# A change to a kernel

A Trainium2 kernel in Tile. Each change is traced through the code before it is run; then its result is given, and at the end why.

## The inputs

From the reference program:

~~~python
D_MODEL = 1024
BATCH = 1
SEQ = 128
DEPTH = 1
DEC_BATCH = 1
DEC_SEQ = 2048
PAST_LEN = 128
GRID_W = 64
EPS = 1e-6
A_WIDTH = D_MODEL // 2
A_HEADS = 4
A_DV = A_WIDTH // A_HEADS
A_KWIDTH = A_WIDTH // 2
A_DK = A_KWIDTH // A_HEADS
A_RANK = 16
A_TAU = 16.0
A_CHUNK = 64
B_WIDTH = D_MODEL // 4
B_KSIZE = 31
C_WIDTH = D_MODEL // 4
C_HEADS = 4
C_HEAD_DIM = C_WIDTH // C_HEADS
C_CHUNK = 128
MIX_WIDTH = A_WIDTH + B_WIDTH + C_WIDTH
D_FF = 4 * D_MODEL
N_MOD = 6
IN_SPLITS = (
    A_KWIDTH,
    2 * A_KWIDTH,
    2 * A_KWIDTH + A_WIDTH,
    2 * A_KWIDTH + 2 * A_WIDTH,
    2 * A_KWIDTH + 2 * A_WIDTH + 2 * A_RANK,
    2 * A_KWIDTH + 2 * A_WIDTH + 2 * A_RANK + 2 * B_WIDTH,
)
IN_WIDTH = 2 * A_KWIDTH + 2 * A_WIDTH + 2 * A_RANK + 2 * B_WIDTH + 2 * C_WIDTH
kernel_name = "hybrid_gla_conformer_gmlp_diffusion_step"
_drawn_inputs = setup_inputs
def setup_inputs(seed: int = 0) -> dict:
    key = jax.random.key(seed)
    ks = jax.random.split(key, 32)
    f32 = jnp.float32
    L = DEPTH
    def nrm(k, shape, scale):
        return jax.random.normal(k, shape, f32) * scale
    return {
        "x_prompt": nrm(ks[0], (BATCH, SEQ, D_MODEL), 1.0),
        "x_sample": nrm(ks[1], (DEC_BATCH, DEC_SEQ, D_MODEL), 1.0),
        "c": nrm(ks[2], (DEC_BATCH, D_MODEL), 1.0),
        "state_gla": nrm(ks[3], (DEC_BATCH, DEPTH, 2, A_HEADS, A_DK, A_DV), 1.0),
        "c_ctx": nrm(ks[4], (D_MODEL,), 1.0),
        "w_mod": nrm(ks[5], (L, D_MODEL, N_MOD * D_MODEL), 0.5 * D_MODEL ** -0.5),
        "b_mod": nrm(ks[6], (L, N_MOD * D_MODEL), 0.05),
        "norm1_g": 1.0 + nrm(ks[7], (L, D_MODEL), 0.05),
        "w_in": nrm(ks[8], (L, D_MODEL, IN_WIDTH), D_MODEL ** -0.5),
        "w_a_gate": nrm(ks[9], (L, 2, A_RANK, A_KWIDTH), A_RANK ** -0.5),
        "b_a_gate": nrm(ks[10], (L, 2, A_KWIDTH), 0.5),
        "a_norm_g": 1.0 + nrm(ks[11], (L, A_DV), 0.05),
        "w_dw": nrm(ks[12], (L, B_KSIZE, 1, B_WIDTH), B_KSIZE ** -0.5),
        "b_ln_g": 1.0 + nrm(ks[13], (L, B_WIDTH), 0.05),
        "b_ln_b": nrm(ks[14], (L, B_WIDTH), 0.05),
        "c_ln_g": 1.0 + nrm(ks[15], (L, C_WIDTH), 0.05),
        "c_ln_b": nrm(ks[16], (L, C_WIDTH), 0.05),
        "w_s": nrm(ks[17], (L, C_HEADS, C_CHUNK, C_CHUNK), C_CHUNK ** -0.5),
        "b_s": 1.0 + nrm(ks[18], (L, C_HEADS, C_CHUNK), 0.1),
        "w_out": nrm(ks[19], (L, MIX_WIDTH, D_MODEL), MIX_WIDTH ** -0.5),
        "norm2_g": 1.0 + nrm(ks[20], (L, D_MODEL), 0.05),
        "w_ff1": nrm(ks[21], (L, D_MODEL, D_FF), D_MODEL ** -0.5),
        "w_ff2": nrm(ks[22], (L, D_FF, D_MODEL), D_FF ** -0.5),
        "final_g": 1.0 + nrm(ks[23], (D_MODEL,), 0.05),
    }
def setup_inputs(seed=0):
    import zlib
    import numpy as np
    out = dict(_drawn_inputs(seed))
    spreads = {}
    factors = {'state_gla': 8.0,
     'a_norm_g': 6.779,
     'b_ln_g': 8.0,
     'b_ln_b': 8.0,
     'c_ln_g': 8.0,
     'c_ln_b': 8.0,
     'b_s': 5.139,
     'norm2_g': 4.658}
    for name, (base, spread) in spreads.items():
        noise = np.random.default_rng([zlib.crc32(name.encode()), seed]).standard_normal(out[name].shape)
        drawn = base * np.exp(spread * noise) if base else spread * noise
        out[name] = __import__('jax').numpy.asarray(drawn.astype(out[name].dtype))
    for name, factor in factors.items():
        out[name] = (out[name] * factor).astype(out[name].dtype)
    return out
~~~

## The kernel

This version passes the check below. Parts that the changes do not touch are left out, as marked.

~~~python
from contextlib import ExitStack
import concourse.bass as bass
import concourse.tile as tile
from concourse import mybir
from concourse.masks import make_identity
from concourse._compat import with_exitstack
F32 = mybir.dt.float32
F32R = mybir.dt.float32r
U32 = mybir.dt.uint32
AF = mybir.ActivationFunctionType
ALU = mybir.AluOpType
AX = mybir.AxisListType
PSUM = bass.MemoryType.PSUM
DRAM = bass.MemoryType.DRAM
P = 128
D = 1024
KD = D // P
NT = 17
NTOK = NT * P
H = 4
DK = 64
DV = 128
CH = 64
W_CONV = 31
PAD = W_CONV // 2
ROW = 64
DFF = 4096
EPS = 1e-6
C_LR = 1536
C_GLU = 1568
C_UV = 2080
GELU_A = 1.0 / 0.044715
GELU_S = 0.7978845608028654 * 0.044715
@with_exitstack
def tile_hybrid(
    ctx: ExitStack,
    tc: tile.TileContext,
    x_prompt, x_sample, c, state_gla, c_ctx, w_mod, b_mod, norm1_g, w_in,
    w_a_gate, b_a_gate, a_norm_g, w_dw, b_ln_g, b_ln_b, c_ln_g, c_ln_b,
    w_s, b_s, w_out, norm2_g, w_ff1, w_ff2, final_g,
    y_prompt, y_sample, new_state,
):
    nc = tc.nc
    V, S, G, T = nc.vector, nc.scalar, nc.gpsimd, nc.tensor
    ld = nc.sync
    st = nc.gpsimd
    def x_rows(t):
        return x_prompt[0] if t == 0 else x_sample[0, (t - 1) * P:t * P, :]
    def y_rows(t):
        return y_prompt[0] if t == 0 else y_sample[0, (t - 1) * P:t * P, :]
    def act(out, in_, func, scale=1.0, bias=0.0, **kw):
        S.activation(out=out, in_=in_, func=func, scale=scale, bias=bias, **kw)
    def stt(out, in0, scalar, in1, op0, op1):
        V.scalar_tensor_tensor(out=out, in0=in0, scalar=scalar, in1=in1, op0=op0, op1=op1)
    dram = ctx.enter_context(tc.tile_pool(name="dram", bufs=1, space=DRAM))
    hT_d = [dram.tile([P, 2, KD, P], F32R, name=f"hT_d{t}") for t in range(NT)]
    qd_d = [dram.tile([P, 512], F32, name=f"qd_d{t}") for t in range(NT)]
    oi_d = [dram.tile([P, 512], F32, name=f"oi_d{t}") for t in range(NT)]
    ss_d = [dram.tile([P, 512], F32, name=f"ss_d{n}") for n in range(2 * NT)]
    mix_d = [dram.tile([P, KD, P], F32, name=f"mix_d{t}") for t in range(NT)]
    x1_d = [dram.tile([P, D], F32, name=f"x1_d{t}") for t in range(NT)]
    mod_d = dram.tile([2, 4096], F32, name="mod_d")
    h2_d = [dram.tile([P, 2, KD, P], F32R, name=f"h2_d{t}") for t in range(NT)]
    const = ctx.enter_context(tc.tile_pool(name="const", bufs=1))
    ident = const.tile([P, P], F32, name="ident")
    make_identity(nc, ident)
    dec = const.tile([P, NT, H, 2], F32, name="dec")
    mhalf = const.tile([P, H], F32, name="mhalf")
    V.memset(mhalf, -0.5)
    S.preload_act_table_set("natural_log_exp_and_others")
    rawp = ctx.enter_context(tc.tile_pool(name="rawp", bufs=1))
    psp = ctx.enter_context(tc.tile_pool(name="psp", bufs=4, space=PSUM))
    def raw():
        return rawp.tile([P, D], F32, tag="raw", name="raw", bufs=3)
    def xp_tile():
        return rawp.tile([P, 1536], F32, tag="xp", name="xp", bufs=3)
    def cacc():
        return rawp.tile([P, D], F32, tag="cacc", name="cacc", bufs=1)
    def zbank():
        return psp.tile([P, 512], F32, tag="z", name="z", bufs=4)
    def gbank():
        return psp.tile([P, 512], F32, tag="g", name="g", bufs=4)
    def rstd_of(out, ss, n, eps=EPS):
        V.tensor_scalar(out, ss, 1.0 / n, eps, op0=ALU.mult, op1=ALU.add)
        G.tensor_tensor(out=out, in0=out, in1=mhalf[:, 0:out.shape[-1]], op=ALU.pow)
    def gelu2(out, ps, tmp):
        act(tmp, ps, AF.Square)
        stt(tmp, tmp, GELU_A, ps, ALU.add, ALU.mult)
        act(tmp, tmp, AF.Tanh, scale=GELU_S)
        stt(out, tmp, 1.0, ps, ALU.add, ALU.mult)
    def fm_cols(pool, vec, n, name):
        t_ = pool.tile([P, n], F32, name=name)
        ld.dma_start(out=t_, in_=vec.rearrange("(k p) -> p k", p=P), allow_slow_non_contiguous=True)
        return t_
    def split(hi, lo, src):
        S.copy(out=hi, in_=src)
        V.tensor_tensor(out=lo, in0=src, in1=hi.bitcast(F32), op=ALU.subtract)
    def mm3(ps, lh, ll, rh, rl, first, last):
        T.matmul(ps, lh, rh, start=first, stop=False)
        T.matmul(ps, lh, rl, start=False, stop=False)
        T.matmul(ps, ll, rh, start=False, stop=last)
    with ExitStack() as p1:
        wp = p1.enter_context(tc.tile_pool(name="wp1", bufs=1))
        cp = p1.enter_context(tc.tile_pool(name="cp1", bufs=1))
        sb = p1.enter_context(tc.tile_pool(name="sb1", bufs=2))
        cs = cp.tile([16, P], F32, name="cs")
        ld.dma_start(out=cs[0:8], in_=c_ctx.rearrange("(k p) -> k p", p=P))
        ld.dma_start(out=cs[8:16], in_=c[0].rearrange("(k p) -> k p", p=P))
        sg0 = cp.tile([16, P], F32, name="sg0")
        act(sg0, cs, AF.Abs)
        act(sg0, sg0, AF.Exp, scale=-1.0)
        act(sg0, sg0, AF.Ln, bias=1.0)
        stt(sg0, cs, 0.0, sg0, ALU.min, ALU.subtract)
        act(sg0, sg0, AF.Exp)
        V.tensor_tensor(out=sg0, in0=sg0, in1=cs, op=ALU.mult)
        pc = gbank()
        T.transpose(pc[:, 0:16], sg0, ident[0:16, 0:16])
        sc = cp.tile([P, 2, KD], F32, name="sc")
        V.tensor_copy(out=sc.rearrange("p c k -> p (c k)"), in_=pc[:, 0:16])
        def prep_load(t):
            xt = xp_tile()[:, 0:D]
            ld.dma_start(out=xt, in_=x_rows(t))
            xn = xp_tile()[:, 0:D]
            ssq = sb.tile([P, 1], F32, name="ssq", bufs=4)
            act(xn, xt, AF.Square, accum_out=ssq)
            rstd_of(ssq, ssq, D)
            V.tensor_scalar(xn, xt, ssq, None, op0=ALU.mult)
            return xn
        xn0 = prep_load(0)
        bm = cp.tile([2, 2 * D], F32, name="bm")
        ld.dma_start(out=bm, in_=b_mod[0:1, 0:2 * D].broadcast_to([2, 2 * D]))
        g1 = fm_cols(cp, norm1_g[0], KD, "g1")
        pm = [zbank() for _ in range(4)]
        for k in range(KD):
            for hf_ in range(2):
                wm = raw()
                ld.dma_start(out=wm, in_=w_mod[0, k * P:(k + 1) * P, hf_ * D:(hf_ + 1) * D])
                for q in range(2):
                    T.matmul(pm[2 * hf_ + q][0:2, :], sc[:, :, k], wm[:, q * 512:(q + 1) * 512],
                             start=k == 0, stop=k == KD - 1)
        for q in range(4):
            V.tensor_tensor(out=bm[:, q * 512:(q + 1) * 512], in0=pm[q][0:2, :], in1=bm[:, q * 512:(q + 1) * 512],
                            op=ALU.add)
        pc = gbank()
        for o in range(16):
            T.transpose(pc[:, 2 * o:2 * o + 2], bm[:, o * P:(o + 1) * P], ident[0:2, 0:2])
        sh1 = cp.tile([P, 2, KD], F32, name="sh1")
        s1 = cp.tile([P, 2, KD], F32, name="s1")
        pcv = pc[:, 0:32].rearrange("p (a k c) -> p a c k", a=2, c=2)
        V.tensor_copy(out=sh1, in_=pcv[:, 0])
        for cd in range(2):
            stt(s1[:, cd, :], pcv[:, 1, cd, :], 1.0, g1, ALU.add, ALU.mult)
        wh, wl = [], []
        rlr = cp.tile([P, KD, 32], F32, name="rlr")
        ld.dma_start(out=rlr, in_=w_in[0, :, C_LR:C_LR + 32].rearrange("(k p) n -> p k n", p=P))
        for k in range(KD):
            rw = raw()
            ld.dma_start(out=rw, in_=w_in[0, k * P:(k + 1) * P, 0:D])
            a_h = wp.tile([P, 1056], F32R, name=f"wh{k}")
            a_l = wp.tile([P, 1056], F32R, name=f"wl{k}")
# ... lines 161 to 166 left out
        wg = cp.tile([P, H, 2, DK], F32R, name="wg")
        wgf = sb.tile([P, H, 2, DK], F32, name="la")
# ... lines 169 to 176 left out
        wgh = sb.tile([P, H, 2, DK], F32R, name="la")
        S.copy(out=wgh, in_=wgf)
        V.tensor_tensor(out=wg, in0=wgf, in1=wgh.bitcast(F32), op=ALU.subtract)
        S.copy(out=wg[0:64], in_=wgh[0:64].bitcast(F32))
        S.copy(out=wg[96:97], in_=wgh[96:97].bitcast(F32))
        tri = [cp.tile([P, P], F32, name=f"tri{z}") for z in range(2)]
        msk = [cp.tile([P, H, CH], F32, name=f"msk{z}") for z in range(2)]
        for z in range(2):
            G.memset(tri[z], 1.0 / 16.0)
            sgn = 1 if z == 0 else -1
            G.affine_select(out=tri[z], in_=tri[z], pattern=[[sgn, P]], compare_op=ALU.is_ge,
                            fill=0.0, base=0, channel_multiplier=-sgn)
# ... lines 189 to 193 left out
        NB = 2
        lrT = [cp.tile([P, P], F32R, name=f"lrT{i}") for i in range(NB)]
        atm = [[cp.tile([P, H, CH], F32, name=f"atm{z}{i}") for i in range(NB)] for z in range(2)]
        abd = [cp.tile([P, H, P], F32, name=f"abd{i}") for i in range(NB)]
# ... lines 198 to 202 left out
        oneh = cp.tile([P, 2, 2], F32, name="oneh")
# ... lines 204 to 207 left out
        def mod_half(b, half):
# ... lines 209 to 224 left out
            if half == 1:
# ... lines 226 to 228 left out
                br = sb.tile([2, 512], F32, name="br", bufs=1)
# ... lines 230 to 232 left out
        def new_ss():
            return sb.tile([P, 512], F32, name="ss", bufs=4)
# ... lines 235 to 238 left out
        def prep(t, xn):
            cd = 0 if t == 0 else 1
            hf = sb.tile([P, KD, P], F32, name="hf", bufs=1)
            hT = sb.tile([P, 2, KD, P], F32R, name="hT", bufs=3)
# ... lines 243 to 256 left out
        for t in range(NT):
# ... lines 258 to 264 left out
            qk = sb.tile([P, 2, H, 2, DK], F32, name="qk", bufs=1)
# ... lines 266 to 278 left out
            lr = sb.tile([P, 32], F32, name="lr")
            v_sb = sb.tile([P, 512], F32, name="v_sb", bufs=2)
# ... lines 281 to 291 left out
            la = sb.tile([P, H, 2, DK], F32, name="la")
# ... lines 293 to 302 left out
            qd = sb.tile([P, H, P], F32, name="qd", bufs=2)
            kd = sb.tile([P, H, P], F32, name="kd", bufs=2)
            ke = sb.tile([P, H, P], F32, name="ke", bufs=1)
            bl = sb.tile([P, H, 2], F32, name="bl")
# ... lines 307 to 324 left out
            for z in range(2):
                pa = gbank().rearrange("p (h t) -> p h t", t=CH)
                zz = slice(z * 64, (z + 1) * 64)
                for h in range(H):
                    for cc in range(2):
                        cs_ = slice(cc * CH, (cc + 1) * CH)
                        T.matmul(pa[cs_, h, :], kd[zz, h, cs_], qd[zz, h, cs_], start=True, stop=True)
                V.copy_predicated(atm[z][i], msk[z].bitcast(U32), pa[:, 0:H, :])
            for cc in range(2):
                cs_ = slice(cc * CH, (cc + 1) * CH)
                G.tensor_tensor(out=abd[i][cs_, :, cs_], in0=atm[0][i][cs_], in1=atm[1][i][cs_], op=ALU.add)
            pk = gbank()
            for h in range(H):
                T.transpose(pk[:, h * P:(h + 1) * P], ke[:, h, :], ident)
            kT = sb.tile([P, 512], F32, name="kT", bufs=1)
            S.copy(out=kT, in_=pk)
            for cc in range(2):
                cs_ = slice(cc * CH, (cc + 1) * CH)
                pd = gbank()
                for h in range(H):
                    hs = slice(h * P, (h + 1) * P)
                    T.matmul(pd[:, hs], kT[cs_, hs], v_sb[cs_, hs], start=True, stop=True)
                n = 2 * t + cc
                nxt = new_ss()
                for h in range(H):
                    hs = slice(h * P, (h + 1) * P)
                    stt(nxt[0:64, hs], s_cur[0:64, hs], dec[0:64, t, h, cc:cc + 1], pd[0:64, hs], ALU.mult, ALU.add)
                if n == 0:
                    ctx_b = sb.tile([P, 512], F32, name="ctxb", bufs=1)
# ... lines 354 to 357 left out
                if n == 1:
                    for h in range(H):
                        hs = slice(h * P, (h + 1) * P)
                        stt(ctx_b[64:128, hs], s_prev[64:128, hs], dec[64:128, 0, h, 0:1], ctx_b[64:128, hs],
                            ALU.mult, ALU.add)
                    st.dma_start(out=new_state[0, 0, 1].rearrange("h k v -> k h v"),
                                 in_=ctx_b[64:128, :].rearrange("k (h v) -> k h v", h=H))
# ... lines 365 to 371 left out
                elif n == 2 * NT - 1:
                    ld.dma_start(out=s_cur[64:128, :].rearrange("k (h v) -> k h v", h=H),
                                 in_=state_gla[0, 0, 1].rearrange("h k v -> k h v"))
                    st.dma_start(out=ss_d[n], in_=s_cur)
                else:
                    s_prev = s_cur
                    s_cur = nxt
# ... lines 379 to 382 left out
            oi = sb.tile([P, 512], F32, name="oi", bufs=1)
            S.copy(out=oi, in_=po)
            st.dma_start(out=oi_d[t], in_=oi)
            if t >= 1:
                mod_half((t - 1) // 2, (t - 1) % 2)
    with ExitStack() as p2:
        wa = p2.enter_context(tc.tile_pool(name="wp2a", bufs=1))
        wb = p2.enter_context(tc.tile_pool(name="wp2b", bufs=1))
        cp = p2.enter_context(tc.tile_pool(name="cp2", bufs=1))
        sb = p2.enter_context(tc.tile_pool(name="sb2", bufs=2))
        wh, wl, gh, gl = [], [], [], []
        for k in range(KD):
            rw = raw()
            ld.dma_start(out=rw, in_=w_in[0, k * P:(k + 1) * P, C_GLU:C_GLU + D])
            a_h = wa.tile([P, D], F32R, name=f"wh2{k}")
            a_l = wa.tile([P, D], F32R, name=f"wl2{k}")
# ... lines 399 to 401 left out
        for k in range(0, KD, 2):
            rw = raw().rearrange("p (k n) -> p k n", k=2)
            ld.dma_start(out=rw, in_=w_in[0, k * P:(k + 2) * P, D:D + 512].rearrange("(k p) n -> p k n", p=P))
            a_h = wb.tile([P, 2, 512], F32R, name=f"gh{k}")
            a_l = wb.tile([P, 2, 512], F32R, name=f"gl{k}")
            split(a_h, a_l, rw)
            gh += [a_h[:, 0], a_h[:, 1]]
            gl += [a_l[:, 0], a_l[:, 1]]
        ang = fm_cols(cp, a_norm_g[0], 1, "ang")
        blg = fm_cols(cp, b_ln_g[0], 2, "blg")
        blb = fm_cols(cp, b_ln_b[0], 2, "blb")
        clg = fm_cols(cp, c_ln_g[0], 2, "clg")
        for v_ in (ang, blg, blb, clg):
            V.tensor_scalar(v_, v_, 0.5, None, op0=ALU.mult)
        wdr = cp.tile([W_CONV, 256], F32, name="wdr")
        ld.dma_start(out=wdr, in_=w_dw[0, :, 0, :])
        wd = cp.tile([P, 2, W_CONV], F32, name="wd")
        for ct in range(2):
            pt = gbank()
            T.transpose(pt[:, 0:W_CONV], wdr[:, ct * P:(ct + 1) * P], ident[0:W_CONV, 0:W_CONV])
            V.tensor_scalar(wd[:, ct, :], pt[:, 0:W_CONV], 0.5, None, op0=ALU.mult)
        wsr = sb.tile([P, H, P], F32, name="sg")
        ld.dma_start(out=wsr, in_=w_s[0].rearrange("h p q -> p h q"))
        wsT = cp.tile([P, H, P], F32, name="wsT")
# ... lines 426 to 428 left out
        V.tensor_copy(out=wsT.rearrange("p h q -> p (h q)"), in_=pt)
        cbr = sb.tile([P, 256], F32, name="cbr", bufs=1)
        ld.dma_start(out=cbr, in_=c_ln_b[0:1, :].broadcast_to([P, 256]))
        bsr = cp.tile([1, H, P], F32, name="bsr")
        ld.dma_start(out=bsr, in_=b_s[0:1])
        one1 = cp.tile([1, 64], F32, name="one1")
        V.memset(one1, 1.0)
        tcn = cp.tile([P, 2, P], F32, name="tcn")
        pt = gbank()
        for h in range(H):
            o_ = pt[(h % 2) * 64:(h % 2 + 1) * 64, (h // 2) * P:(h // 2 + 1) * P]
            T.matmul(o_, cbr[:, h * 64:(h + 1) * 64], wsT[:, h, :], start=True, stop=False)
            T.matmul(o_, one1, bsr[:, h, :], start=False, stop=True)
        V.tensor_scalar(tcn.rearrange("p a b -> p (a b)"), pt[:, 0:256], 0.5, None, op0=ALU.mult)
        def layer_norm_stats(in_, eps):
            bst = sb.tile([P, 6], F32, name="bst", bufs=4)
            V.bn_stats(bst, in_)
            mv = sb.tile([P, 2], F32, name="mv", bufs=4)
            V.bn_aggr(mv, bst)
            rstd_of(mv[:, 1:2], mv[:, 1:2], 1, eps)
            return mv
        class Conv:
            def __init__(self, tiles):
                self.tiles = tiles
                self.rw = P if tiles[0] == 0 else ROW
                self.nr = len(tiles) * P // self.rw
                n = 2 * self.nr * (self.rw + 2 * PAD)
                self.xp = xp_tile()[:, 0:n].rearrange("p (c r w) -> p c r w", c=2, r=self.nr)
                for ct in range(2):
                    G.memset(self.xp[:, ct, :, 0:PAD], 0.0)
                    G.memset(self.xp[:, ct, :, PAD + self.rw:], 0.0)
            def put(self, t, src):
                r = self.tiles.index(t) * P // self.rw
                n = P // self.rw
                for ct in range(2):
                    S.copy(out=self.xp[:, ct, r:r + n, PAD:PAD + self.rw],
                           in_=src[:, ct * P:(ct + 1) * P].rearrange("p (r w) -> p r w", r=n))
            def steps(self):
                nt = len(self.tiles) * P
                self.acc = cacc().rearrange("p (c n) -> p c n", c=2)
                def tap(ct, w):
                    o_ = self.acc[:, ct, 0:nt].rearrange("p (r w) -> p r w", r=self.nr)
                    i_ = self.xp[:, ct, :, w:w + self.rw]
                    if w == 0:
                        V.tensor_scalar(o_, i_, wd[:, ct, 0:1], None, op0=ALU.mult)
                    else:
                        stt(o_, i_, wd[:, ct, w:w + 1], o_, ALU.mult, ALU.add)
                def norm(j):
                    t = self.tiles[j]
                    js = slice(j * P, (j + 1) * P)
                    pc = gbank()
                    for ct in range(2):
                        T.transpose(pc[:, ct * P:(ct + 1) * P], self.acc[:, ct, js], ident)
                    mv = layer_norm_stats(pc[:, 0:256], EPS)
                    yb = sb.tile([P, 256], F32, name="yb")
                    V.tensor_scalar(yb, pc[:, 0:256], mv[:, 0:1], mv[:, 1:2], op0=ALU.subtract, op1=ALU.mult)
                    pc = gbank()
                    for ct in range(2):
                        T.transpose(pc[:, ct * P:(ct + 1) * P], yb[:, ct * P:(ct + 1) * P], ident)
                    ob = sb.tile([P, 2, P], F32, name="ob")
                    th = sb.tile([P, 2, P], F32, name="th", bufs=1)
                    for ct in range(2):
                        p_ = pc[:, ct * P:(ct + 1) * P]
                        act(th[:, ct, :], p_, AF.Tanh, scale=blg[:, ct:ct + 1], bias=blb[:, ct:ct + 1])
                        act(ob[:, ct, :], p_, AF.Identity, scale=blg[:, ct:ct + 1], bias=blb[:, ct:ct + 1])
                    stt(ob, th, 1.0, ob, ALU.add, ALU.mult)
                    st.dma_start(out=mix_d[t][:, 4:6, :], in_=ob)
                for w in range(W_CONV):
                    for ct in range(2):
                        yield lambda ct=ct, w=w: tap(ct, w)
                for j in range(len(self.tiles)):
                    yield lambda j=j: norm(j)
        def run(steps, n):
            for _ in range(n):
                f = next(steps, None)
                if f is None:
                    return
                f()
        cgroups = [[0], [13, 14, 15, 16], [9, 10, 11, 12], [5, 6, 7, 8], [2, 3, 4], [1]]
        order = [0] + list(range(NT - 1, 0, -1))
        conv = None
        pending = iter(())
        r_next = None
        for t in order:
            hT = sb.tile([P, 2, KD, P], F32R, name="hT2", bufs=3)
            st.dma_start(out=hT, in_=hT_d[t])
            if conv is None or t not in conv.tiles:
                conv = Conv([g for g in cgroups if t in g][0])
            pz = zbank()
            for k in range(KD):
                mm3(pz, hT[:, 0, k], hT[:, 1, k], wh[k][:, 0:512], wl[k][:, 0:512], k == 0, k == KD - 1)
            ag = sb.tile([P, 256], F32, name="ag")
            act(ag, pz[:, 256:512], AF.Tanh, scale=0.5)
            stt(ag, ag, 1.0, pz[:, 0:256], ALU.add, ALU.mult)
            pt = gbank()
            for ct in range(2):
                T.transpose(pt[:, ct * P:(ct + 1) * P], ag[:, ct * P:(ct + 1) * P], ident)
            conv.put(t, pt)
            run(pending, 6)
            pz = zbank()
            for k in range(KD):
                mm3(pz, hT[:, 0, k], hT[:, 1, k], wh[k][:, 512:1024], wl[k][:, 512:1024], k == 0, k == KD - 1)
            uv = sb.tile([P, 512], F32, name="uv")
            gelu2(uv, pz, uv)
            mv = layer_norm_stats(uv[:, 256:512], 4 * EPS)
            V.tensor_scalar(uv[:, 256:512], uv[:, 256:512], mv[:, 0:1], mv[:, 1:2],
                            op0=ALU.subtract, op1=ALU.mult)
            pg = gbank()
            for h in range(H):
                T.matmul(pg[(h % 2) * 64:(h % 2 + 1) * 64, (h // 2) * P:(h // 2 + 1) * P],
                         uv[:, 256 + h * 64:256 + (h + 1) * 64], wsT[:, h, :], start=True, stop=True)
            pu = gbank()
            for ct in range(2):
                T.transpose(pu[:, ct * P:(ct + 1) * P], uv[:, ct * P:(ct + 1) * P], ident)
            oc = sb.tile([P, 2, P], F32, name="oc")
            for ct in range(2):
                stt(oc[:, ct, :], pg[:, ct * P:(ct + 1) * P], clg[:, ct:ct + 1], tcn[:, ct, :], ALU.mult, ALU.add)
            V.tensor_tensor(out=oc, in0=oc, in1=pu[:, 0:256].rearrange("p (c n) -> p c n", c=2), op=ALU.mult)
            st.dma_start(out=mix_d[t][:, 6:8, :], in_=oc)
            run(pending, 6)
            pz = zbank()
            for k in range(KD):
                mm3(pz, hT[:, 0, k], hT[:, 1, k], gh[k], gl[k], k == 0, k == KD - 1)
            sg = sb.tile([P, 512], F32, name="sg")
            act(sg, pz, AF.Tanh, scale=0.5)
            stt(sg, sg, 1.0, pz, ALU.add, ALU.mult)
            qd = sb.tile([P, H, P], F32, name="qd2")
            ld.dma_start(out=qd.rearrange("p h t -> p (h t)"), in_=qd_d[t])
            oi = sb.tile([P, 512], F32, name="oi2")
            ld.dma_start(out=oi, in_=oi_d[t])
            po = gbank()
            for cc in (1, 0):
                n = 2 * t + cc
                r = sb.tile([P, 512], F32, name="r", bufs=4)
                ld.dma_start(out=r, in_=ss_d[n])
                if t > 0:
                    if r_next is not None:
                        tn, cn = (n + 1) // 2, (n + 1) % 2
                        for h in range(H):
                            hs = slice(h * P, (h + 1) * P)
                            stt(r[64:128, hs], r_next[64:128, hs], dec[64:128, tn, h, cn:cn + 1], r[64:128, hs],
                                ALU.mult, ALU.add)
                    r_next = r
                cs_ = slice(cc * CH, (cc + 1) * CH)
                for h in range(H):
                    hs = slice(h * P, (h + 1) * P)
                    T.matmul(po[cs_, hs], qd[:, h, cs_], r[:, hs], start=True, stop=True)
            V.tensor_tensor(out=oi, in0=oi, in1=po, op=ALU.add)
            osq = sb.tile([P, 512], F32, name="osq", bufs=1)
            s4 = sb.tile([P, H], F32, name="s4")
            act(osq, oi, AF.Square)
            V.tensor_reduce(out=s4, in_=osq.rearrange("p (h v) -> p h v", h=H), axis=AX.X, op=ALU.add)
            rstd_of(s4, s4, DV)
            for h in range(H):
                hs = slice(h * P, (h + 1) * P)
                stt(oi[:, hs], oi[:, hs], s4[:, h:h + 1], sg[:, hs], ALU.mult, ALU.mult)
            pt = gbank()
            for h in range(H):
                T.transpose(pt[:, h * P:(h + 1) * P], oi[:, h * P:(h + 1) * P], ident)
            oa = sb.tile([P, 512], F32, name="oa", bufs=1)
            S.mul(oa, pt, ang[:, 0:1])
            st.dma_start(out=mix_d[t][:, 0:4, :], in_=oa.rearrange("p (h t) -> p h t", h=H))
            run(pending, 6)
            if t == conv.tiles[0]:
                run(pending, 100)
                pending = conv.steps()
        run(pending, 100)
    GA, GB = list(range(16, 7, -1)), list(range(7, -1, -1))
    BLK = 3 * P
    NF = DFF // P
    CF = 2
    WB = 14
    wp = ctx.enter_context(tc.tile_pool(name="wp3", bufs=1))
    hp = ctx.enter_context(tc.tile_pool(name="hp", bufs=1))
    yp = ctx.enter_context(tc.tile_pool(name="yp", bufs=1))
    def wtile():
        return wp.tile([P, D], F32R, tag="w", name="w", bufs=WB)
    def ytile(dt=F32):
        return yp.tile([P, D], dt, tag="y", name="y", bufs=9)
    def h2_block():
        return [hp.tile([P, KD, BLK], F32R, tag=f"h2{a}", name=f"h2{a}", bufs=3) for a in range(2)]
    def g2row(dst, cd):
        ld.dma_start(out=dst, in_=mod_d[cd:cd + 1, 3 * D:4 * D].broadcast_to([P, D]))
    h2 = {}
    with ExitStack() as p3:
        sb = p3.enter_context(tc.tile_pool(name="sb3", bufs=2))
        wh, wl = [], []
        for k in range(KD):
            rw = raw()
            ld.dma_start(out=rw, in_=w_out[0, k * P:(k + 1) * P, :])
            a_h = wtile()
            a_l = wtile() if k < KD - 2 else ytile(F32R)
            split(a_h, a_l, rw)
            wh.append(a_h)
            wl.append(a_l)
        g1r = cacc()
        ld.dma_start(out=g1r, in_=mod_d[1:2, 0:D].broadcast_to([P, D]))
        g2 = fm_cols(sb, norm2_g[0], KD, "g2")
        sh2 = sb.tile([P, 2, KD], F32, name="sh2", bufs=1)
        s2 = sb.tile([P, 2, KD], F32, name="s2", bufs=1)
        for cd in range(2):
            ld.dma_start(out=sh2[:, cd, :], in_=mod_d[cd, D:2 * D].rearrange("(k p) -> p k", p=P),
                         allow_slow_non_contiguous=True)
            ld.dma_start(out=s2[:, cd, :], in_=mod_d[cd, 2 * D:3 * D].rearrange("(k p) -> p k", p=P),
                         allow_slow_non_contiguous=True)
            stt(s2[:, cd, :], s2[:, cd, :], 1.0, g2, ALU.add, ALU.mult)
        for grp in (GA, GB):
            for j, t in enumerate(grp):
                cd = 0 if t == 0 else 1
                if t == 0:
                    g1r = cacc()
                    ld.dma_start(out=g1r, in_=mod_d[0:1, 0:D].broadcast_to([P, D]))
                mt = xp_tile()[:, 0:D]
                ld.dma_start(out=mt, in_=mix_d[t].rearrange("p k t -> p (k t)"))
                mh, ml = ytile(F32R), ytile(F32R)
                split(mh, ml, mt)
                x1 = xp_tile()[:, 0:D]
                ld.dma_start(out=x1, in_=x_rows(t))
                tmp = ytile()
                for half in range(2):
                    fs = slice(half * 512, (half + 1) * 512)
                    pz = zbank()
                    for k in range(KD):
                        ks = slice(k * P, (k + 1) * P)
                        mm3(pz, mh[:, ks], ml[:, ks], wh[k][:, fs], wl[k][:, fs], k == 0, k == KD - 1)
                    V.tensor_tensor(out=tmp[:, fs], in0=pz, in1=g1r[:, fs], op=ALU.mult)
                    V.tensor_tensor(out=x1[:, fs], in0=tmp[:, fs], in1=x1[:, fs], op=ALU.add)
                st.dma_start(out=x1_d[t], in_=x1)
                ssq = sb.tile([P, 1], F32, name="ssq3", bufs=2)
                act(tmp, x1, AF.Square, accum_out=ssq)
                rstd_of(ssq, ssq, D)
                V.tensor_scalar(tmp, x1, ssq, None, op0=ALU.mult)
                hf = ytile().rearrange("p (k t) -> p k t", k=KD)
                for kq in range(2):
                    pt = gbank()
                    for kk in range(4):
                        k = kq * 4 + kk
                        T.transpose(pt[:, kk * P:(kk + 1) * P], tmp[:, k * P:(k + 1) * P], ident)
                    for kk in range(4):
                        k = kq * 4 + kk
                        act(hf[:, k, :], pt[:, kk * P:(kk + 1) * P], AF.Identity, scale=s2[:, cd, k:k + 1],
                            bias=sh2[:, cd, k:k + 1])
                if grp is GA:
                    if j % 3 == 0:
                        h2[0, j // 3] = h2_block()
                    b_ = h2[0, j // 3]
                    js = slice(j % 3 * P, (j % 3 + 1) * P)
                    split(b_[0][:, :, js], b_[1][:, :, js], hf)
                else:
                    hs2 = [ytile(F32R).rearrange("p (k t) -> p k t", k=KD) for _ in range(2)]
                    split(hs2[0], hs2[1], hf)
                    for a in range(2):
                        st.dma_start(out=h2_d[t][:, a], in_=hs2[a])
    sb = ctx.enter_context(tc.tile_pool(name="sb4", bufs=2))
    def epilogue(t, y):
        cd = 0 if t == 0 else 1
        if rows["cd"] != cd:
            rows["g2"] = cacc()
            g2row(rows["g2"], cd)
            rows["cd"] = cd
        x1 = raw()
        ld.dma_start(out=x1, in_=x1_d[t])
        V.tensor_tensor(out=y, in0=y, in1=rows["g2"], op=ALU.mult)
        V.tensor_tensor(out=x1, in0=x1, in1=y, op=ALU.add)
        ssq = sb.tile([P, 1], F32, name="ssq4", bufs=4)
        act(y, x1, AF.Square, accum_out=ssq)
        rstd_of(ssq, ssq, D)
        stt(y, x1, ssq, fgr, ALU.mult, ALU.mult)
        st.dma_start(out=y_rows(t), in_=y)
    rows = {"cd": None, "g2": None}
    fgr = sb.tile([P, D], F32, name="fgr", bufs=1)
    ld.dma_start(out=fgr, in_=final_g.unsqueeze(0).broadcast_to([P, D]))
    ya = {}
    def ff1(gi, grp, b, nt, w1):
        ft = xp_tile().bitcast(F32R).rearrange("p (f a n) -> p f a n", f=CF, a=2)
        n = nt * P
        for ff in range(CF):
            pf = zbank()
            for k in range(KD):
                ks = slice(k * P, (k + 1) * P)
                mm3(pf[:, 0:n], w1[ff][0][:, ks], w1[ff][1][:, ks], h2[gi, b][0][:, k, 0:n], h2[gi, b][1][:, k, 0:n],
                    k == 0, k == KD - 1)
            rl = sb.tile([P, BLK], F32, name="rl", bufs=2)
            act(rl[:, 0:n], pf[:, 0:n], AF.Relu)
            V.tensor_tensor(out=rl[:, 0:n], in0=rl[:, 0:n], in1=rl[:, 0:n], op=ALU.mult)
            split(ft[:, ff, 0, 0:n], ft[:, ff, 1, 0:n], rl[:, 0:n])
        return ft
    def ff2(gi, grp, b, nt, ft, w2, first, last):
        for jj in range(nt):
            j = b * 3 + jj
            js = slice(jj * P, (jj + 1) * P)
            if first:
                ya[gi, j] = ytile()
            y = ya[gi, j]
            for half in range(2):
                hs = slice(half * 512, (half + 1) * 512)
                py = gbank()
                for ff in range(CF):
                    mm3(py, ft[:, ff, 0, js], ft[:, ff, 1, js], w2[ff][0][:, hs], w2[ff][1][:, hs],
                        ff == 0, ff == CF - 1)
                if first:
                    V.tensor_copy(out=y[:, hs], in_=py)
                else:
                    V.tensor_tensor(out=y[:, hs], in0=py, in1=y[:, hs], op=ALU.add)
            if last:
                epilogue(grp[j], y)
    prev = None
    for gi, grp in enumerate((GA, GB)):
        nblk = (len(grp) + 2) // 3
        for fc in range(NF // CF):
            w1, w2 = [], []
            for ff in range(CF):
                f = fc * CF + ff
                rw = raw()
                ld.dma_start(out=rw.rearrange("p (k n) -> p k n", k=KD),
                             in_=w_ff1[0, :, f * P:(f + 1) * P].rearrange("(k p) n -> p k n", p=P))
                w1.append((wtile(), wtile()))
                split(w1[-1][0], w1[-1][1], rw)
            for ff in range(CF):
                f = fc * CF + ff
                rw = raw()
                ld.dma_start(out=rw, in_=w_ff2[0, f * P:(f + 1) * P, :])
                w2.append((wtile(), wtile()))
                split(w2[-1][0], w2[-1][1], rw)
            for b in range(nblk):
                nt = min(3, len(grp) - 3 * b)
                if gi == 1 and fc == 0:
                    h2[1, b] = h2_block()
# ... lines 757 to 764 left out
_INS = ['x_prompt', 'x_sample', 'c', 'state_gla', 'c_ctx', 'w_mod', 'b_mod', 'norm1_g', 'w_in',
        'w_a_gate', 'b_a_gate', 'a_norm_g', 'w_dw', 'b_ln_g', 'b_ln_b', 'c_ln_g', 'c_ln_b',
        'w_s', 'b_s', 'w_out', 'norm2_g', 'w_ff1', 'w_ff2', 'final_g']
_OUTS = [((1, 128, 1024), 'float32'), ((1, 2048, 1024), 'float32'), ((1, 1, 2, 4, 64, 128), 'float32')]
def kernel(**inputs):
# ... lines 770 to 776 left out
    for name in _INS:
        a = _np.ascontiguousarray(inputs[name])
        arrays[f"in_{name}_dram"] = a
        args.append(nc.dram_tensor(f"in_{name}_dram", a.shape, _mybir.dt.from_np(a.dtype), kind="ExternalInput").ap())
    for i, (shape, dtype) in enumerate(_OUTS):
        dt = _mybir.dt.from_np(_np.dtype(dtype))
        args.append(nc.dram_tensor(f"out_{i}_dram", shape, dt, kind="ExternalOutput").ap())
# ... lines 784 to 788 left out
~~~

## The check

Each version is built for the chip and then run in the instruction-level simulator with its race detector on. The run must end, and the outputs must be finite and agree with the reference within bounds. A version can fail by a data race, a semaphore race, a deadlock, NaN or inf, wrong values, a read of memory that it has not written, or a refusal by the build. The simulator fills memory that was never written with NaN and refuses most reads of bytes that still belong to an earlier tile. Tile gives a tile its slot at its first write; tiles of one tag take their slots in the order in which the code first writes them, while other ready work may be reordered; a deadlock over slots is found when the kernel is built. The race detector takes semaphore waits and drains, with what follows from them, as order. Queue order serves between TensorE's matmuls and transposes, except in the row-tile case below; on another engine it does not order a compute instruction's write after an earlier compute instruction's read, whatever the distance. It also counts as data races, when nothing orders them, two engines on one PSUM bank and 32-partition quadrant, reads included; two matmuls from different row tiles of one tiling mode into one bank and quadrant; and two Pool instructions in which different Q7 cores both read or both write the same 16 partitions, the cores being counted from each operand's start partition. A wait on an engine's compute instruction covers its earlier compute instructions. Most reads of SBUF or PSUM bytes last written under another tensor's name are refused, padding included.

## Change 1, to the kernel above

~~~diff
--- before.py
+++ after.py
@@ -1,3 +1,4 @@
+import itertools
 from contextlib import ExitStack
 import concourse.bass as bass
 import concourse.tile as tile
@@ -67,7 +68,6 @@
     dec = const.tile([P, NT, H, 2], F32, name="dec")
     mhalf = const.tile([P, H], F32, name="mhalf")
     V.memset(mhalf, -0.5)
-    S.preload_act_table_set("natural_log_exp_and_others")
     rawp = ctx.enter_context(tc.tile_pool(name="rawp", bufs=1))
     psp = ctx.enter_context(tc.tile_pool(name="psp", bufs=4, space=PSUM))
     def raw():
@@ -107,11 +107,9 @@
         ld.dma_start(out=cs[0:8], in_=c_ctx.rearrange("(k p) -> k p", p=P))
         ld.dma_start(out=cs[8:16], in_=c[0].rearrange("(k p) -> k p", p=P))
         sg0 = cp.tile([16, P], F32, name="sg0")
-        act(sg0, cs, AF.Abs)
-        act(sg0, sg0, AF.Exp, scale=-1.0)
-        act(sg0, sg0, AF.Ln, bias=1.0)
-        stt(sg0, cs, 0.0, sg0, ALU.min, ALU.subtract)
-        act(sg0, sg0, AF.Exp)
+        act(sg0, cs, AF.Tanh, scale=0.5)
+        S.preload_act_table_set("natural_log_exp_and_others")
+        V.tensor_scalar(sg0, sg0, 0.5, 0.5, op0=ALU.mult, op1=ALU.add)
         V.tensor_tensor(out=sg0, in0=sg0, in1=cs, op=ALU.mult)
         pc = gbank()
         T.transpose(pc[:, 0:16], sg0, ident[0:16, 0:16])
@@ -408,14 +406,14 @@
             gh += [a_h[:, 0], a_h[:, 1]]
             gl += [a_l[:, 0], a_l[:, 1]]
         ang = fm_cols(cp, a_norm_g[0], 1, "ang")
-        blg = fm_cols(cp, b_ln_g[0], 2, "blg")
-        blb = fm_cols(cp, b_ln_b[0], 2, "blb")
+        blg = fm_cols(const, b_ln_g[0], 2, "blg")
+        blb = fm_cols(const, b_ln_b[0], 2, "blb")
         clg = fm_cols(cp, c_ln_g[0], 2, "clg")
         for v_ in (ang, blg, blb, clg):
             V.tensor_scalar(v_, v_, 0.5, None, op0=ALU.mult)
         wdr = cp.tile([W_CONV, 256], F32, name="wdr")
         ld.dma_start(out=wdr, in_=w_dw[0, :, 0, :])
-        wd = cp.tile([P, 2, W_CONV], F32, name="wd")
+        wd = const.tile([P, 2, W_CONV], F32, name="wd")
         for ct in range(2):
             pt = gbank()
             T.transpose(pt[:, 0:W_CONV], wdr[:, ct * P:(ct + 1) * P], ident[0:W_CONV, 0:W_CONV])
@@ -440,13 +438,14 @@
             T.matmul(o_, cbr[:, h * 64:(h + 1) * 64], wsT[:, h, :], start=True, stop=False)
             T.matmul(o_, one1, bsr[:, h, :], start=False, stop=True)
         V.tensor_scalar(tcn.rearrange("p a b -> p (a b)"), pt[:, 0:256], 0.5, None, op0=ALU.mult)
-        def layer_norm_stats(in_, eps):
-            bst = sb.tile([P, 6], F32, name="bst", bufs=4)
+        def normalize(out, in_, eps):
+            bst = const.tile([P, 6], F32, name="bst", bufs=2)
             V.bn_stats(bst, in_)
-            mv = sb.tile([P, 2], F32, name="mv", bufs=4)
-            V.bn_aggr(mv, bst)
+            mv = const.tile([P, 3], F32, name="mv", bufs=2)
+            V.bn_aggr(mv[:, 0:2], bst)
             rstd_of(mv[:, 1:2], mv[:, 1:2], 1, eps)
-            return mv
+            stt(mv[:, 2:3], mv[:, 0:1], -1.0, mv[:, 1:2], ALU.mult, ALU.mult)
+            act(out, in_, AF.Identity, scale=mv[:, 1:2], bias=mv[:, 2:3])
         class Conv:
             def __init__(self, tiles):
                 self.tiles = tiles
@@ -479,14 +478,14 @@
                     pc = gbank()
                     for ct in range(2):
                         T.transpose(pc[:, ct * P:(ct + 1) * P], self.acc[:, ct, js], ident)
-                    mv = layer_norm_stats(pc[:, 0:256], EPS)
-                    yb = sb.tile([P, 256], F32, name="yb")
-                    V.tensor_scalar(yb, pc[:, 0:256], mv[:, 0:1], mv[:, 1:2], op0=ALU.subtract, op1=ALU.mult)
+                    tmp = raw()
+                    yb = tmp[:, 0:256]
+                    normalize(yb, pc[:, 0:256], EPS)
                     pc = gbank()
                     for ct in range(2):
                         T.transpose(pc[:, ct * P:(ct + 1) * P], yb[:, ct * P:(ct + 1) * P], ident)
-                    ob = sb.tile([P, 2, P], F32, name="ob")
-                    th = sb.tile([P, 2, P], F32, name="th", bufs=1)
+                    ob = tmp[:, 256:512].rearrange("p (c n) -> p c n", c=2)
+                    th = tmp[:, 512:768].rearrange("p (c n) -> p c n", c=2)
                     for ct in range(2):
                         p_ = pc[:, ct * P:(ct + 1) * P]
                         act(th[:, ct, :], p_, AF.Tanh, scale=blg[:, ct:ct + 1], bias=blb[:, ct:ct + 1])
@@ -504,7 +503,7 @@
                 if f is None:
                     return
                 f()
-        cgroups = [[0], [13, 14, 15, 16], [9, 10, 11, 12], [5, 6, 7, 8], [2, 3, 4], [1]]
+        cgroups = [[0], [13, 14, 15, 16], [9, 10, 11, 12], [5, 6, 7, 8], [3, 4], [1, 2]]
         order = [0] + list(range(NT - 1, 0, -1))
         conv = None
         pending = iter(())
@@ -530,9 +529,7 @@
                 mm3(pz, hT[:, 0, k], hT[:, 1, k], wh[k][:, 512:1024], wl[k][:, 512:1024], k == 0, k == KD - 1)
             uv = sb.tile([P, 512], F32, name="uv")
             gelu2(uv, pz, uv)
-            mv = layer_norm_stats(uv[:, 256:512], 4 * EPS)
-            V.tensor_scalar(uv[:, 256:512], uv[:, 256:512], mv[:, 0:1], mv[:, 1:2],
-                            op0=ALU.subtract, op1=ALU.mult)
+            normalize(uv[:, 256:512], uv[:, 256:512], 4 * EPS)
             pg = gbank()
             for h in range(H):
                 T.matmul(pg[(h % 2) * 64:(h % 2 + 1) * 64, (h // 2) * P:(h // 2 + 1) * P],
@@ -576,12 +573,14 @@
             V.tensor_tensor(out=oi, in0=oi, in1=po, op=ALU.add)
             osq = sb.tile([P, 512], F32, name="osq", bufs=1)
             s4 = sb.tile([P, H], F32, name="s4")
-            act(osq, oi, AF.Square)
-            V.tensor_reduce(out=s4, in_=osq.rearrange("p (h v) -> p h v", h=H), axis=AX.X, op=ALU.add)
+            for h in range(H):
+                hs = slice(h * P, (h + 1) * P)
+                act(osq[:, hs], oi[:, hs], AF.Square, accum_out=s4[:, h:h + 1])
             rstd_of(s4, s4, DV)
             for h in range(H):
                 hs = slice(h * P, (h + 1) * P)
-                stt(oi[:, hs], oi[:, hs], s4[:, h:h + 1], sg[:, hs], ALU.mult, ALU.mult)
+                S.mul(osq[:, hs], oi[:, hs], s4[:, h:h + 1])
+            V.tensor_tensor(out=oi, in0=osq, in1=sg, op=ALU.mult)
             pt = gbank()
             for h in range(H):
                 T.transpose(pt[:, h * P:(h + 1) * P], oi[:, h * P:(h + 1) * P], ident)
@@ -590,9 +589,7 @@
             st.dma_start(out=mix_d[t][:, 0:4, :], in_=oa.rearrange("p (h t) -> p h t", h=H))
             run(pending, 6)
             if t == conv.tiles[0]:
-                run(pending, 100)
-                pending = conv.steps()
-        run(pending, 100)
+                pending = itertools.chain(pending, conv.steps())
     GA, GB = list(range(16, 7, -1)), list(range(7, -1, -1))
     BLK = 3 * P
     NF = DFF // P
@@ -605,6 +602,8 @@
         return wp.tile([P, D], F32R, tag="w", name="w", bufs=WB)
     def ytile(dt=F32):
         return yp.tile([P, D], dt, tag="y", name="y", bufs=9)
+    def xtile(dt=F32):
+        return sb.tile([P, D], dt, tag="ex", name="ex", bufs=2)
     def h2_block():
         return [hp.tile([P, KD, BLK], F32R, tag=f"h2{a}", name=f"h2{a}", bufs=3) for a in range(2)]
     def g2row(dst, cd):
@@ -638,11 +637,13 @@
                 if t == 0:
                     g1r = cacc()
                     ld.dma_start(out=g1r, in_=mod_d[0:1, 0:D].broadcast_to([P, D]))
-                mt = xp_tile()[:, 0:D]
+                if grp is GA and j < 8:
+                    run(pending, 20 if j < 7 else 1000)
+                mt = ytile()
                 ld.dma_start(out=mt, in_=mix_d[t].rearrange("p k t -> p (k t)"))
-                mh, ml = ytile(F32R), ytile(F32R)
+                mh, ml = xtile(F32R), xtile(F32R)
                 split(mh, ml, mt)
-                x1 = xp_tile()[:, 0:D]
+                x1 = ytile()
                 ld.dma_start(out=x1, in_=x_rows(t))
                 tmp = ytile()
                 for half in range(2):
@@ -658,7 +659,7 @@
                 act(tmp, x1, AF.Square, accum_out=ssq)
                 rstd_of(ssq, ssq, D)
                 V.tensor_scalar(tmp, x1, ssq, None, op0=ALU.mult)
-                hf = ytile().rearrange("p (k t) -> p k t", k=KD)
+                hf = tmp.rearrange("p (k t) -> p k t", k=KD)
                 for kq in range(2):
                     pt = gbank()
                     for kk in range(4):
~~~

### Trace

1. The diff, in order.
- `import itertools`; the first `preload_act_table_set` is removed.
- sg0: Abs/Exp/Ln/Exp becomes Tanh, a preload, and a VectorE `tensor_scalar`; buffers `sg0`, `cs`.
- `blg`, `blb`, `wd` move from `cp` to `const`.
- `layer_norm_stats` becomes `normalize`: `bst`, `mv` in `const` with bufs=2, `mv` is [P, 3], and ScalarE applies the result.
- `Conv.norm`: `yb`, `ob`, `th` become slices of one `raw()` tile.
- `cgroups`: the end is `[3, 4], [1, 2]` instead of `[2, 3, 4], [1]`.
- The uv normalization calls `normalize` in place.
- `s4` comes from four accumulating Squares; the scaling by `s4` moves to `S.mul` into `osq`.
- Both `run(pending, 100)` calls go; `itertools.chain` appends the steps.
- `xtile` is new: tag "ex", two 4 KiB slots in the current `sb`.
- Phase 3 runs `pending` for j < 8; `mt` and `x1` move from tag "xp" to "y", `mh`/`ml` from "y" to "ex", `hf` becomes a view of `tmp`.

2. sg0. Sigmoid(x) = 0.5·tanh(x/2) + 0.5, and the following multiply by `cs` gives silu. All of `sg0` is written before it is read. The Trainium skill (ScalarE: Activation LUTs) says that the back end puts a load before each activation that needs one, so dropping the early preload is a matter of time, not of values.

3. `normalize`. mv[:, 2] = mean·(−1)·rstd, and Identity(in·rstd + mv2) = (in − mean)·rstd. `bn_aggr` writes columns 0:2, `stt` writes column 2, and only then does `act` read them. The scale and bias are [P, 1] operands in SBUF, legal for ScalarE; the input is PSUM or SBUF. In place on `uv` each element is read before its own write. Values close.

4. `norm` slices of one raw tile: yb 0:256, ob 256:512, th 512:768, disjoint and inside 1024. Each is written before its read. `raw` has 3 slots and the tile is released after the DMA to `mix_d`. Closed by itself; raw's order in phase 3 is taken up below.

5. `s4`. Every column h is written by its accumulating Square before `rstd_of`. `S.mul` then overwrites `osq`, whose squares have no other reader. The final product is oi·s4·sg as before. Closed.

6. How many steps outlive p2? A group has 62 taps plus one norm per tile, and each tile of the loop runs 18.
- [0]: 63 steps, consumed over t = 16..13 (72 calls).
- [13..16] and [9..12]: 66 each, consumed over the next four tiles each.
- [5..8]: 66 appended at the end of t = 5; t = 4 and t = 3 consume 36, leaving 30.
- At the end of t = 3, the 64 steps of [3, 4] are appended: 94 pending. t = 2 and t = 1 consume 36: the 30, then 6 taps of [3, 4].
- At the end of t = 1 the 64 steps of [1, 2] are appended.
So 58 steps of [3, 4] and all 64 of [1, 2], 122 in all, remain when p2 closes. `steps` is a generator, so `self.acc = cacc()` runs at a group's first step: the acc of [3, 4] is first written inside p2, that of [1, 2] only in phase 3.

7. Does phase 3 run them before `mix_d` is read? GA is 16..8 and reads tiles finished earlier: `mix_d[8..16]` need only groups done in p2. j = 0..6 run 20 each, 140 ≥ 122, so everything is issued by j = 6, before GB reads tiles 7..0. Data order in the code is right. Moving `wd`, `blg`, `blb`, `bst`, `mv` to `const` keeps them alive past p2, and `xp`, `cacc`, `raw`, `gbank` are in outer pools. `ident` is in `const` too.

8. xp slots. The last three groups hold at most [5..8], [3, 4], [1, 2] together: 3 slots, and bufs is 3. `mt` and `x1` no longer take "xp", so the kept tiles are not disturbed. ff1 takes xp only after the steps end. Closed.

9. y slots. Two held by `wl`; one GA trip takes mt, x1, tmp (3); GB adds two hs2. That is 7 of 9. `xtile` holds mh, ml in its two slots; the next trip waits for their matmuls. Closed.

10. Space in phase 3, where `ex` adds 8 KiB. Outer: raw 12288, xp 18432, cacc 4096 = 34816. w 14·4096 = 57344; h2 6·12288 = 73728; y 9·4096 = 36864. Sum 202752. sb3: ex 8192, and g2, sh2, s2, ssq3 about 256 with 32-byte rounding. const: 512 + 544 + 32 plus blg, blb, wd, bst, mv rounded to 448 = 1536. Total 212736 against the about 208 KiB that the Trainium skill gives as usable. It fits on this rounding, by about 100 bytes; thin but not a refusal shown by the lines.

11. cacc. `return rawp.tile([P, D], F32, tag="cacc", name="cacc", bufs=1)` is one slot. Its tenants from the acc of [3, 4] to the second `g1r`, in code order of first write:
- a: acc of [3, 4], first tap in p2, later taps and norms in phase 3;
- b: `g1r = cacc()` before the phase 3 loop, written by `ld.dma_start(out=g1r, in_=mod_d[1:2, 0:D]...)`;
- c: acc of [1, 2], first tap in phase 3 after the 58 steps, that is at j = 2 (20 + 20 + 18 = 58);
- d: the second `g1r`, at t == 0.
In the old code both runs of 100 ended all accs inside p2, so b met a free slot. Here it does not.

12. Can b be given up for c? b is read by `V.tensor_tensor(out=tmp[:, fs], in0=pz, in1=g1r[:, fs], op=ALU.mult)` for t = 16 down to 1. b is therefore not released before the multiply of t = 1. That multiply needs `pz`, made from `mt`, loaded from `mix_d[1]`. Columns 4:6 of `mix_d[1]` are written by the norm of group [1, 2], which reads c. c's first write needs the slot that b holds. So c waits for b, b's release waits for t = 1 (and t = 2), and t = 1 waits for c: a cycle with one slot.

13. Could another order escape it? First writes of one tag follow the code, so c cannot go before b. Reordering other ready work does not touch the cycle, since every edge is a data dependency or the slot itself.

14. An earlier cycle also shows. b waits for a's release, meaning a's two norms at j = 2. Those take `gbank()` tiles that follow j = 0's `pt` in tag "g". j = 0's `pt` is a transpose of `tmp`, which depends on x1 and so on g1r, that is b. So b waits for a's norms, which wait through tag "g" for j = 0, which waits for b. This one alone also stalls the schedule.

15. Weighing. Values, liveness and space close on the printed lines, the space only narrowly. The one-slot tag `cacc`, shared by a still-running convolution and a row held for sixteen tiles, gives a cycle on every schedule, and it is found while the kernel is built, before any run could show a race or wrong value. The forecast is a deadlock over slots.

Verdict before the run: it deadlocks (chance of passing: 3 in 100).

### Result

The version deadlocked.

~~~text
DeadlockException: Deadlock detected!
Tile cacc_8055 (needed by I-8056, InstDMACopy from kernel.py::624) is waiting for a slot of tag 'cacc' (without tag= or offset=, a tile's tag is its name) of pool 'rawp' (bufs=1); all of that tag's slots are held by cacc_7984.
If the tiles on a line above must be live at the same time, raise bufs= for their tag or give some of them another tag.
  line 785, in kernel: with _tile.TileContext(nc) as tc:
~~~

## Trying a fix

Steps 11 and 12 found this fault. The message's waiting tile `cacc_8055`, written by an `InstDMACopy`, is likely their tenant b, the first `g1r`, and the holder `cacc_7984` is likely a, the acc of [3, 4]. A repair needs a home for b outside `cacc`; step 9 leaves two free "y" slots.

~~~diff
--- before.py
+++ after.py
@@ -621,5 +621,5 @@
             wh.append(a_h)
             wl.append(a_l)
-        g1r = cacc()
+        g1r = ytile()
         ld.dma_start(out=g1r, in_=mod_d[1:2, 0:D].broadcast_to([P, D]))
         g2 = fm_cols(sb, norm2_g[0], KD, "g2")
~~~

In `cacc` the acc of [3, 4], the acc of [1, 2], the `g1r` of t = 0 and the rows of `epilogue` now follow one another, each done before the next first write. In phase 3 tag "y" needs at most two `wl`, `g1r` and five tiles of a trip: eight of nine. No bytes are added, but the about 100 bytes of room counted for phase 3 stay the chief risk, besides a race or value fault that the deadlock hid. Chance of passing: 83 in 100.

The patched version passed the check.

The pass confirms that a "y" slot for the first `g1r` ends the deadlock, with the space sufficient; the patched version was not run on a chip. It cures the fault for the check and gives up one "y" slot, nothing of the change. "Steps 11 and 12 found this fault" is half right: step 12 has `g1r` holding the slot, while in the message it waits, as in step 14. The `g1r` at t = 0 needs no edit.

## Why change 1 failed

The row never got the "cacc" slot, so the cycle is the one through tag "g". It turns on the checker's stated rules: a tile takes its slot at its first write, and tiles of one tag are first written in code order. The change drops both `run(pending, 100)` calls and chains the steps. When p2 closes, 6 of the 62 taps of [3, 4] are done; the other 56 and two norms come in trips j = 0 to 2, after `g1r` in the code. Before those norms, j = 0 and j = 1 each ask for two `pt` tiles of tag "g", and the norms' `pc` tiles must follow them. Each such `pt` holds transposes of `tmp`, which comes from `x1` and hence from `g1r`. The message gives only the first link; the rest is read from the code. In the first kernel the two runs of 100 ended every acc inside p2.

On a chip. The build stops while the instructions are being ordered, so no program exists and nothing reaches a chip.

The trace in hindsight. The forecast of a deadlock was right. Step 14 decided it: its cycle fits the message, the row waiting for an acc whose norms wait through tag "g".

The cycle of step 12 is also in the code, but lies behind it: the row never got the slot that step 12 has it hold. The patched version lacks both, since that row has left "cacc".

Step 6's counts of 58, 64 and 122, and step 11's 20 + 20 + 18 = 58, recount correctly.

Step 4 is false in "raw's order in phase 3 is taken up below": no later step takes it up. The patched version still uses `raw()` in the norms, and its pass settles the doubt in the simulator. Step 10's verdict that the space fits is borne out by that build, since the patch adds no bytes; its margin of about 100 bytes rests on assumed rounding.

To carry over. When deferred work is carried past a phase boundary, check every tag whose slots it may still hold in full against the next phase's first use of that tag. Check also whether the work's remaining tiles, in that tag or in others, queue behind that use or behind tiles that need it.
